# A change to a kernel

A Trainium2 kernel in Tile for eight cores. Each change is traced through the code before it is run; then its result is given, and at the end why.

## The inputs

From the reference program:

~~~python
D_MODEL = 1024
BATCH = 1
SEQ = 1024
DEPTH = 1
HEAD_DIM = 64
FOX_HEADS = 8
DIL_GROUPS = ((128, 1), (512, 4), (2048, 16))
DIL_HEADS_PER_GROUP = 4
DIL_HEADS = DIL_HEADS_PER_GROUP * len(DIL_GROUPS)
D_FF = 4 * D_MODEL
ROPE_THETA = 500000.0
ROPE_DIM = HEAD_DIM // 4
Q_BLOCK = 128
EPS = 1e-6
NEG_INF = -1e30
FOX_W = FOX_HEADS * HEAD_DIM
DIL_W = DIL_HEADS * HEAD_DIM
DIL_OUT_W = DIL_HEADS_PER_GROUP * HEAD_DIM
IN_SPLIT_SIZES = (FOX_W, FOX_W, FOX_W, FOX_HEADS, DIL_W, DIL_W, DIL_W, D_MODEL, D_MODEL)
D_IN = sum(IN_SPLIT_SIZES)
kernel_name = 'hybrid_fox_dilated_gated_block'
_drawn_inputs = setup_float32
def setup_float32(seed: int = 0) -> dict:
    key = jax.random.key(0)
    ks = jax.random.split(key, 12)
    f32 = jnp.float32
    def nrm(k, shape, fan_in):
        return jax.random.normal(k, shape, f32) * (fan_in ** -0.5)
    return {
        'x': jax.random.normal(ks[0], (BATCH, SEQ, D_MODEL), f32),
        'norm_attn_g': 1.0 + 0.02 * jax.random.normal(ks[1], (DEPTH, D_MODEL), f32),
        'w_in': nrm(ks[2], (DEPTH, D_MODEL, D_IN), D_MODEL),
        'b_forget': 2.0 + 0.5 * jax.random.normal(ks[3], (DEPTH, FOX_HEADS), f32),
        'w_branch_a': nrm(ks[4], (DEPTH, FOX_W, D_MODEL), FOX_W),
        'w_branch_b': nrm(ks[5], (DEPTH, DIL_OUT_W, D_MODEL), DIL_OUT_W),
        'w_out': nrm(ks[6], (DEPTH, D_MODEL, D_MODEL), D_MODEL),
        'norm_mlp_g': 1.0 + 0.02 * jax.random.normal(ks[7], (DEPTH, D_MODEL), f32),
        'w_up': nrm(ks[8], (DEPTH, D_MODEL, D_FF), D_MODEL),
        'w_down': nrm(ks[9], (DEPTH, D_FF, D_MODEL), D_FF),
        'norm_final_g': 1.0 + 0.02 * jax.random.normal(ks[10], (D_MODEL,), f32),
    }
def setup_float32(seed=0):
    import zlib
    import numpy as np
    out = dict(_drawn_inputs(seed))
    spreads = {}
    factors = {'norm_attn_g': 6.822, 'norm_mlp_g': 8.932, 'norm_final_g': 8.483}
    for name, (base, spread) in spreads.items():
        noise = np.random.default_rng([zlib.crc32(name.encode()), seed]).standard_normal(out[name].shape)
        drawn = base * np.exp(spread * noise) if base else spread * noise
        out[name] = __import__('jax').numpy.asarray(drawn.astype(out[name].dtype))
    for name, factor in factors.items():
        out[name] = (out[name] * factor).astype(out[name].dtype)
    return out
def setup_inputs():
    return {k: jnp.asarray(v).astype(jnp.bfloat16) for k, v in setup_float32(0).items()}
~~~

## The kernel

This version passes the check below.

~~~python
import numpy as np
import concourse.bass as bass
from concourse import mybir
F32 = mybir.dt.float32
BF16 = mybir.dt.bfloat16
F16 = mybir.dt.float16
ACT = mybir.ActivationFunctionType
ALU = mybir.AluOpType
AX = mybir.AxisListType
NEG = -1.0e30
EPS = 1e-6
NW = 15
GROUPS = [list(range(8))]
def input_shard_spec():
    return {}
def _np_bf16():
    import ml_dtypes
    return ml_dtypes.bfloat16
def _tables():
    i = np.arange(128)
    tau = np.where(i < 64, 2 * i, 2 * (i - 64) + 1)
    m = np.arange(128)
    out = {}
    out["ident"] = np.eye(128)
    ok = tau[None, :] <= tau[:, None]
    out["fS"] = np.where(ok, 0, NEG)
    out["fT"] = np.where(ok.T, 0, NEG)
    d = m[:, None] - m[None, :]
    g2 = [np.where((d % 8 == 0) & (d + 128 * j >= 0), 0, NEG) for j in (3, 2, 1, 0)]
    g1 = [np.where((d % 2 == 0) & (d + 128 * j >= 0) & (d + 128 * j <= 256), 0, NEG) for j in (0, 1, 2)]
    MS, MT = [], []
    for p in range(2):
        g0 = {}
        for e in (-1, 0, 1):
            diff = (2 * m + p)[:, None] - (128 * e + tau)[None, :]
            g0[e] = np.where((diff >= 0) & (diff <= 128), 0, NEG)
        blocks = g2 + [g0[0], g0[1], g1[0], g1[1], g0[-1], g1[2]]
        MS.append(np.concatenate(blocks, 1))
        MT.append(np.concatenate([b.T for b in blocks], 1))
    out["MS"] = np.stack(MS)
    out["MT"] = np.stack(MT)
    inv = np.power(np.float32(500000.0), -np.arange(8, dtype=np.float32) * 2.0 / 16)
    def cs(t):
        a = (t.astype(np.float32)[..., None] * inv).astype(np.float32)
        c, s_ = np.cos(a), np.sin(a)
        return np.concatenate([c, c, s_, s_], -1).astype(np.float32)
    ropeA = cs(128 * np.arange(8)[None, :] + tau[:, None]).reshape(128, 256)
    ropeB = np.stack([cs(2 * (128 * np.arange(4)[None, :] + m[:, None]) + p).reshape(128, 128) for p in range(2)])
    tri = (tau[:, None] <= tau[None, :]).astype(np.float32)
    return out, np.concatenate([tri, np.ones((128, 128), np.float32), ropeA], 1), ropeB
def kernel(tc, ins, outs):
    nc = tc.nc
    x = ins["x"]
    w_in = ins["w_in"][0].rearrange("(k p) c -> p k c", p=128)
    wa_d = ins["w_branch_a"][0].rearrange("(k p) c -> p k c", p=128)
    wb_d = ins["w_branch_b"][0].rearrange("(k p) c -> p k c", p=128)
    wo_d = ins["w_out"][0].rearrange("(k p) c -> p k c", p=128)
    wu_d = ins["w_up"][0].rearrange("(k p) c -> p k c", p=128)
    wd_d = ins["w_down"][0].rearrange("(k p) c -> p k c", p=128)
    out = outs[0]
    bf = _np_bf16()
    tabs, tri_np, ropeB_np = _tables()
    inl = {k: nc.inline_tensor(np.ascontiguousarray(v.astype(bf)), name="tb_" + k) for k, v in tabs.items()}
    inl_tri = nc.inline_tensor(np.ascontiguousarray(tri_np.astype(np.float32)), name="tb_tri")
    inl_rb = nc.inline_tensor(np.ascontiguousarray(ropeB_np), name="tb_ropeb")
    from contextlib import ExitStack
    st = ExitStack()
    with st:
        cst = st.enter_context(tc.sbuf_pool(name="cst", bufs=1))
        wk = st.enter_context(tc.sbuf_pool(name="wk", bufs=1))
        w8 = st.enter_context(tc.sbuf_pool(name="w8", bufs=NW))
        ps = st.enter_context(tc.psum_pool(name="ps", bufs=2))
        def P(name, shape=(128, 512), dt=F32):
            return ps.tile(list(shape), dt, name=name, tag="p", bufs=6)
        def PO(name, shape=(128, 512), dt=F32):
            return ps.tile(list(shape), dt, name=name, tag="po", bufs=2)
        def slot(name, shape, dt=BF16):
            return w8.tile(list(shape), dt, name=name, tag="w")
        ld = nc.sync.dma_start
        xt = []
        def load_x(R):
            t = xs_[R // 4][:, R % 4, :]
            xv = x[0, R * 128:(R + 1) * 128, :].rearrange("(i w) d -> w i d", w=2)
            for w in range(2):
                ld(out=t[w * 64:(w + 1) * 64, :], in_=xv[w])
            xt.append(t)
        nc.scalar.preload_act_table_set("natural_log_exp_and_others")
        xs_ = [slot("xA", [128, 4, 1024]), slot("xB", [128, 4, 1024])]
        load_x(0)
        g1v = cst.tile([128, 8], BF16, name="g1v")
        ld(out=g1v[:], in_=ins["norm_attn_g"][0].rearrange("(k p) -> p k", p=128))
        ident = cst.tile([128, 128], BF16, name="ident")
        ld(out=ident[:], in_=inl["ident"][:, :])
        load_x(1)
        pid = nc.sync.partition_id()
        par = pid % 2
        hj = pid // 2
        f64 = pid * 64
        j64 = hj * 64
        QB, KB, VB = 1544, 2312, 3080
        GA = 3848
        WA = slot("WA", [128, 8, 336])
        WB = slot("WB", [128, 8, 448])
        def lw(t, c, off, n=64):
            ld(out=t[:, :, c:c + n], in_=w_in[:, :, bass.ds(off, n)], allow_slow_non_contiguous=True)
        lw(WA, 0, j64 + VB)
        lw(WA, 64, f64 + 1024)
        lw(WA, 128, j64 + KB)
        lw(WA, 192, pid + 1536, 1)
        bfor = cst.tile([128, 1], BF16, name="bfor")
        ld(out=bfor[:], in_=ins["b_forget"][0:1, bass.ds(pid, 1)].to_broadcast([128, 1]))
        load_x(2)
        load_x(3)
        lw(WA, 208, f64)
        lw(WA, 272, f64 + 512)
        load_x(4)
        load_x(5)
        hTa = slot("hTa", [128, 4, 1024], F16)
        hTb = slot("hTb", [128, 4, 1024], F16)
        hown = slot("hown", [128, 8, 512], F16)
        def hk(k):
            return (hTa if k < 4 else hTb)[:, k % 4, :]
        idh = cst.tile([128, 128], F16, name="idh")
        nc.vector.tensor_copy(idh[:], ident[:])
        nhalf = cst.tile([128, 1], F32, name="nhalf")
        nc.vector.memset(nhalf[:], -0.5)
        qf = cst.tile([128, 1024], F16, name="qf")
        kf = cst.tile([128, 1024], F16, name="kf")
        qD = cst.tile([128, 3, 512], F16, name="qD")
        k0 = cst.tile([128, 1024], F16, name="k0")
        k1 = cst.tile([128, 512], F16, name="k1")
        k2 = cst.tile([128, 512], F16, name="k2")
        aA = cst.tile([128, 8, 216], F16, name="aA")
        aB = cst.tile([128, 4, 450], F16, name="aB")
        F4 = cst.tile([128, 8, 4], F16, name="F4")
        xrA = wk.tile([128, 8, 16], F32, name="xrA")
        xrB = wk.tile([128, 4, 5, 16], F32, name="xrB")
        zf = wk.tile([128, 8], F32, name="zf")
        one8 = wk.tile([128, 8], F32, name="one8")
        G = nc.gpsimd
        def memsets(i):
            if i == 0:
                G.memset(aA[:].rearrange("p r (a c) -> p r a c", a=3)[:, :, 0:2, 64:65], 1.0)
                G.memset(aB[:, :, 384:385], 1.0)
                G.memset(aB[:, :, 449:450], 1.0)
                G.memset(F4[:, :, 0:1], 64.0)
                G.memset(one8[:], 1.0)
            elif i == 1:
                G.memset(qf[64:128, :], 0.0)
            elif i == 2:
                G.memset(qf[64:68, :], 64.0)
            elif i == 3:
                G.memset(qf[64:65, :], 0.0)
            elif i == 4:
                G.memset(kf[64:128, :], 0.0)
            elif i == 5:
                G.memset(k0[64:128, :], 0.0)
                G.memset(k0[64:65, :], 64.0)
            elif i == 6:
                for t in (k1, k2):
                    G.memset(t[64:128, :], 0.0)
                    G.memset(t[64:65, :], 64.0)
            else:
                G.memset(qD[64:128], 0.0)
        wd = []
        def load_wd(i):
            n_, c = i // 4, i % 4
            t = slot("wd%d" % i, [128, 8, 512])
            ld(out=t[:], in_=wd_d[:, c * 8:(c + 1) * 8, n_ * 512:(n_ + 1) * 512])
            wd.append(t)
        def norm_tile(R):
            t = xt[R]
            ss = wk.tile([128, 1], F32, name="ss", tag="ss", bufs=4)
            junk = wk.tile([128, 1024], BF16, name="junk", tag="junk", bufs=2)
            nc.scalar.activation(junk[:], t[:], ACT.Square, accum_out=ss[:])
            r = wk.tile([128, 1], F32, name="rs", tag="rs", bufs=4)
            nc.vector.tensor_scalar(ss[:], ss[:], 1.0 / 1024, EPS, ALU.mult, ALU.add)
            G.tensor_tensor(r[:], ss[:], nhalf[:], ALU.pow)
            dg = wk.tile([128, 128], F16, name="dg", tag="dg", bufs=3)
            nc.vector.tensor_scalar(dg[:], ident[:], r[:], None, ALU.mult)
            pa, pb = P("pxa", (128, 4, 128)), P("pxb", (128, 4, 128))
            for k in range(8):
                nc.tensor.matmul((pa if k < 4 else pb)[:, k % 4, :], t[:, k * 128:(k + 1) * 128], dg[:], start=True, stop=True)
            cols = slice(R * 128, (R + 1) * 128)
            nc.vector.tensor_tensor(hTa[:, :, cols], pa[:], g1v[:, 0:4].unsqueeze(2).to_broadcast([128, 4, 128]), ALU.mult)
            nc.scalar.activation(hTb[:, 3, cols], pb[:, 3, :], ACT.Copy, scale=g1f[:, 7:8])
            nc.vector.tensor_tensor(hTb[:, 0:3, cols], pb[:, 0:3, :], g1v[:, 4:7].unsqueeze(2).to_broadcast([128, 3, 128]), ALU.mult)
            G.tensor_copy(hown[:, 0:4, R * 64:(R + 1) * 64], hTa[:, :, bass.ds(pv * 64 + R * 128, 64)])
            G.tensor_copy(hown[:, 4:8, R * 64:(R + 1) * 64], hTb[:, :, bass.ds(pv * 64 + R * 128, 64)])
        g1f = cst.tile([128, 8], F32, name="g1f")
        nc.vector.tensor_copy(g1f[:], g1v[:])
        def projA(R):
            pA = P("pA")
            for k in range(8):
                nc.tensor.matmul(pA[:, 0:193], hk(k)[:, R * 128:(R + 1) * 128], WA[:, k, 0:193], start=(k == 0), stop=(k == 7))
            nc.scalar.copy(aA[:, R, :].rearrange("p (a c) -> p a c", a=3)[:, :, 0:64], pA[:, 0:192].rearrange("p (a c) -> p a c", a=3))
            nc.vector.tensor_copy(xrA[:, R, :], pA[:, 128:144])
            nc.vector.tensor_scalar(zf[:, R:R + 1], pA[:, 192:193], bfor[:], None, ALU.add)
        def projQK(h):
            pq = P("pq")
            for k in range(8):
                nc.tensor.matmul(pq[:], WA[:, k, 208:336], hk(k)[:, h * 512:(h + 1) * 512], start=(k == 0), stop=(k == 7))
            nc.scalar.mul(qf[0:64, h * 512:(h + 1) * 512], pq[0:64, :], 0.125)
            nc.vector.tensor_copy(kf[0:64, h * 512:(h + 1) * 512], pq[64:128, :])
        for i, o_ in enumerate((QB, QB + 256, QB + 512, KB + 256, KB + 512, VB + 256, VB + 512)):
            lw(WB, i * 64, j64 + o_)
        load_x(6)
        load_x(7)
        pv = nc.gpsimd.partition_id() % 2
        rB = cst.tile([128, 4, 32], F32, name="rB")
        ld(out=rB[:].rearrange("p a b -> p (a b)"), in_=inl_rb[bass.ds(par, 1), :, :].rearrange("o p c -> (o p) c"))
        tri = cst.tile([128, 512], F32, name="tri")
        ld(out=tri[:], in_=inl_tri[:, :])
        def rope(xr, cos, sin, o1, o2, shp, nm, lo, hi):
            A_ = wk.tile(shp, F32, name="rpA" + nm)
            B_ = wk.tile(shp, F32, name="rpB" + nm)
            G.tensor_tensor(A_[:], xr, cos, ALU.mult)
            G.tensor_tensor(B_[:], xr, sin, ALU.mult)
            G.tensor_tensor(o1, lo(A_), hi(B_), ALU.subtract)
            G.tensor_tensor(o2, hi(A_), lo(B_), ALU.add)
        def projB(b):
            pB = [None]
            def part(k0_, k1_):
                if k0_ == 0:
                    pB[0] = P("pB")
                for k in range(k0_, k1_):
                    nc.tensor.matmul(pB[0][:, 0:448], hown[:, k, b * 128:(b + 1) * 128], WB[:, k, :], start=(k == 0), stop=(k == 7))
                if k1_ == 8:
                    nc.scalar.copy(aB[:, b, 0:384], pB[0][:, 0:384])
                    nc.vector.tensor_copy(aB[:, b, 385:449], pB[0][:, 384:448])
                    nc.vector.tensor_copy(xrB[:, b], pB[0][:, 0:320].rearrange("p (h d) -> p h d", d=64)[:, :, 0:16])
                    qk = aB[:, b, 0:320].rearrange("p (h d) -> p h d", d=64)
                    rope(xrB[:, b], rB[:, b, 0:16].unsqueeze(1).to_broadcast([128, 5, 16]),
                         rB[:, b, 16:32].unsqueeze(1).to_broadcast([128, 5, 16]),
                         qk[:, :, 0:8], qk[:, :, 8:16], [128, 5, 16], "b", lambda t: t[:, :, 0:8], lambda t: t[:, :, 8:16])
            return [lambda: part(0, 4), lambda: part(4, 8)]
        fillB = [projB(b) for b in range(4)]
        for R in range(8):
            norm_tile(R)
            memsets(R)
            if R >= 1:
                projA(R - 1)
            if R == 4:
                projQK(0)
            if R >= 6:
                for f in fillB[R - 6]:
                    f()
        fS = cst.tile([128, 128], BF16, name="fS")
        fT = cst.tile([128, 128], BF16, name="fT")
        ld(out=fS[:], in_=inl["fS"][:, :])
        ld(out=fT[:], in_=inl["fT"][:, :])
        MS = cst.tile([128, 1280], BF16, name="MS")
        MT = cst.tile([128, 1280], BF16, name="MT")
        ld(out=MS[:], in_=inl["MS"][bass.ds(par, 1), :, :].rearrange("o p c -> (o p) c"))
        ld(out=MT[:], in_=inl["MT"][bass.ds(par, 1), :, :].rearrange("o p c -> (o p) c"))
        wgb = slot("wgb", [128, 4096])
        wg = wgb[:, 0:2048].rearrange("p (k c) -> p k c", c=256)
        wb = wgb[:, 2048:4096].rearrange("p (k c) -> p k c", c=1024)
        for i in range(2):
            ld(out=wg[:, :, i * 128:(i + 1) * 128], in_=w_in[:, :, bass.ds(pid * 128 + (GA + i * 1024), 128)])
        xo = cst.tile([128, 1024], BF16, name="xo")
        xv = x[0, bass.ds(pid * 128, 128), :].rearrange("(i w) d -> w i d", w=2)
        for w in range(2):
            ld(out=xo[w * 64:(w + 1) * 64, :], in_=xv[w])
        wa = slot("wa", [128, 4, 1024])
        ld(out=wa[:], in_=wa_d)
        ld(out=wb, in_=wb_d)
        wo = []
        for n_ in range(2):
            t = slot("wo%d" % n_, [128, 8, 512])
            ld(out=t[:], in_=wo_d[:, :, n_ * 512:(n_ + 1) * 512])
            wo.append(t)
        g2v = cst.tile([128, 8], BF16, name="g2v")
        ld(out=g2v[:], in_=ins["norm_mlp_g"][0].rearrange("(k p) -> p k", p=128))
        gfv = cst.tile([128, 1024], BF16, name="gfv")
        ld(out=gfv[:], in_=ins["norm_final_g"][:].unsqueeze(0).to_broadcast([128, 1024]))
        wu = []
        def load_wu(c):
            t = slot("wu%d" % c, [128, 8, 512])
            ld(out=t[:], in_=wu_d[:, :, c * 512:(c + 1) * 512])
            wu.append(t)
        for c in range(4):
            load_wu(c)
        projA(7)
        az = wk.tile([128, 8], F32, name="az")
        nc.vector.tensor_scalar(az[:], zf[:], -1.0, None, ALU.mult)
        nc.vector.tensor_tensor(az[:], az[:], zf[:], ALU.min)
        nc.scalar.activation(az[:], az[:], ACT.Exp)
        nc.scalar.activation(az[:], az[:], ACT.Ln, bias=1.0)
        nc.scalar.preload_act_table_set("exp_and_others")
        lf = wk.tile([128, 8], F32, name="lf")
        nc.vector.scalar_tensor_tensor(lf[:], zf[:], 0.0, az[:], ALU.min, ALU.subtract)
        cs = wk.tile([128, 8], F32, name="cs")
        nc.vector.tensor_tensor_scan(cs[:], one8[:], lf[:], 0.0, ALU.mult, ALU.add)
        nc.vector.tensor_tensor(cs[:], cs[:], lf[:], ALU.subtract)
        for f in fillB[2]:
            f()
        projQK(1)
        load_wu(4)
        load_wu(5)
        load_wu(6)
        pF = PO("pF")
        nc.tensor.matmul(pF[:, 0:8], tri[:, 0:128], lf[:], start=True, stop=False)
        nc.tensor.matmul(pF[:, 0:8], tri[:, 128:256], cs[:], start=False, stop=True)
        nF = wk.tile([128, 8], F32, name="nF")
        nc.vector.tensor_scalar(nF[:], pF[:, 0:8], -1.0 / 64, None, ALU.mult)
        for i in range(3):
            nc.vector.tensor_copy(F4[:, :, 1 + i], nF[:])
            if i < 2:
                nc.vector.tensor_tensor(nF[:], nF[:], F4[:, :, 1 + i], ALU.subtract)
        for f in fillB[3]:
            f()
        for h in range(2):
            pr = P("pr")
            for b in range(4):
                nc.tensor.matmul(pr[64:68, b * 128:(b + 1) * 128], F4[:, h * 4 + b, :], idh[:], start=True, stop=True)
            (nc.scalar.copy if h else nc.vector.tensor_copy)(kf[64:68, h * 512:(h + 1) * 512], pr[64:68, :])
        rA = tri[:, 256:512].rearrange("p (r c) -> p r c", c=32)
        rope(xrA[:], rA[:, :, 0:16], rA[:, :, 16:32], aA[:, :, 144:152], aA[:, :, 152:160], [128, 8, 16], "a",
             lambda t: t[:, :, 0:8], lambda t: t[:, :, 8:16])
        fill = []
        def trK0():
            pt0 = P("pt0", (128, 1024), F16)
            for R in range(8):
                nc.tensor.transpose(pt0[0:64, R * 128:(R + 1) * 128], aA[:, R, 144:208], idh[:])
            nc.scalar.copy(k0[0:64, :], pt0[0:64, :])
        def trB1():
            pt1 = P("pt1", (128, 1024), F16)
            for b in range(4):
                nc.tensor.transpose(pt1[:, b * 128:(b + 1) * 128], aB[:, b, 0:128], idh[:])
                nc.tensor.transpose(pt1[:, 512 + b * 128:512 + (b + 1) * 128], aB[:, b, 128:256], idh[:])
            nc.scalar.mul(qD[0:64, 0, :], pt1[0:64, 0:512], 0.125)
            nc.vector.tensor_scalar(qD[0:64, 1, :], pt1[64:128, 0:512], 0.125, None, ALU.mult)
            nc.scalar.mul(qD[0:64, 2, :], pt1[0:64, 512:1024], 0.125)
            nc.vector.tensor_copy(k1[0:64, :], pt1[64:128, 512:1024])
        def trB2():
            pt2 = P("pt2", (128, 1024), F16)
            for b in range(4):
                nc.tensor.transpose(pt2[0:64, b * 128:(b + 1) * 128], aB[:, b, 256:320], idh[:])
            nc.vector.tensor_copy(k2[0:64, :], pt2[0:64, 0:512])
        gS = cst.tile([128, 8, 256], F16, name="gS")
        def gates(a, h):
            pg = [None]
            def part(k0_, k1_):
                if k0_ == 0:
                    pg[0] = P("pg")
                for k in range(k0_, k1_):
                    nc.tensor.matmul(pg[0][:], wg[:, k, a * 128:(a + 1) * 128], hk(k)[:, h * 512:(h + 1) * 512], start=(k == 0), stop=(k == 7))
                if k1_ == 8:
                    nc.scalar.activation(gS[:, h * 4:h * 4 + 4, a * 128:(a + 1) * 128], pg[0][:].rearrange("p (s t) -> p s t", s=4), ACT.Tanh, scale=0.5)
            return [lambda: part(0, 4), lambda: part(4, 8)]
        for a in range(2):
            for h in range(2):
                fill += gates(a, h)
        def run_fill(n):
            for _ in range(min(n, len(fill))):
                fill.pop(0)()
        po_cur = {}
        oF = cst.tile([64, 1024], BF16, name="oF")
        oD = cst.tile([64, 512], BF16, name="oD")
        def put_mrow(mx, q_ap, ncol):
            negm = wk.tile([128, 1], F16, name="negm", tag="negm", bufs=4)
            if ncol == 1:
                nc.vector.tensor_scalar(negm[:], mx[:, 0:1], -1.0 / 64, None, ALU.mult)
            elif ncol == 2:
                nc.vector.tensor_scalar(negm[:], mx[:, 0:1], mx[:, 1:2], -1.0 / 64, ALU.max, ALU.mult)
            else:
                nc.vector.tensor_scalar(mx[:, 0:1], mx[:, 0:1], mx[:, 1:2], None, ALU.max)
                nc.vector.tensor_scalar(negm[:], mx[:, 0:1], mx[:, 2:3], -1.0 / 64, ALU.max, ALU.mult)
            return negm
        class Fox:
            def __init__(self, b):
                self.b = b
            def s(self):
                b = self.b
                n = 128 * (b + 1)
                mx = wk.tile([128, 4], F32, name="mx", tag="mx", bufs=4)
                nb_ = 0
                for c0 in range(0, n, 512):
                    w_ = min(512, n - c0)
                    t = P("sf")
                    last = c0 + w_ == n
                    nc.tensor.matmul(t[:, 0:w_], qf[:, b * 128:(b + 1) * 128], kf[:, c0:c0 + w_], start=True, stop=not last)
                    if last:
                        nc.tensor.matmul(t[:, w_ - 128:w_], ident[:], fS[:], start=False, stop=True)
                    nc.vector.reduce_max(mx[:, nb_:nb_ + 1], t[:, 0:w_], axis=AX.X)
                    nb_ += 1
                self.negm = put_mrow(mx, None, nb_)
            def m(self):
                pm = P("pm")
                nc.tensor.matmul(pm[64:65, 0:128], self.negm[:], idh[:], start=True, stop=True)
                nc.scalar.copy(qf[64:65, self.b * 128:(self.b + 1) * 128], pm[64:65, 0:128])
            def t(self):
                b = self.b
                self.p = []
                for c0 in range(0, b + 1, 4):
                    e = min(c0 + 4, b + 1)
                    t = P("sTf")
                    for kt in range(c0, e):
                        o_ = t[:, (kt - c0) * 128:(kt - c0 + 1) * 128]
                        nc.tensor.matmul(o_, kf[:, kt * 128:(kt + 1) * 128], qf[:, b * 128:(b + 1) * 128], start=True, stop=kt != b)
                        if kt == b:
                            nc.tensor.matmul(o_, ident[:], fT[:], start=False, stop=True)
                    pT = wk.tile([128, 512], BF16, name="pT", tag="pT", bufs=8)
                    nc.scalar.activation(pT[:, 0:(e - c0) * 128], t[:, 0:(e - c0) * 128], ACT.Exp)
                    self.p.append(pT)
            def v(self):
                b = self.b
                po = PO("poF", (128, 65))
                for kt in range(b + 1):
                    nc.tensor.matmul(po[:], self.p[kt // 4][:, (kt % 4) * 128:(kt % 4 + 1) * 128], aA[:, kt, 72:137],
                                     start=(kt == 0), stop=(kt == b))
                fin_o(po, oF[:, b * 128:(b + 1) * 128])
        def fin_o(po, dst):
            rc = wk.tile([128, 1], F32, name="rc1", tag="rc1", bufs=4)
            nc.vector.reciprocal(rc[:], po[:, 64:65])
            ot = wk.tile([128, 64], BF16, name="ot", tag="ot", bufs=4)
            nc.vector.tensor_scalar(ot[:], po[:, 0:64], rc[:], None, ALU.mult)
            pt = P("pto", (128, 1024), BF16)
            nc.tensor.transpose(pt[0:64, 0:128], ot[:], ident[:])
            nc.vector.tensor_copy(dst, pt[0:64, 0:128])
        class Dil:
            def __init__(self, b):
                self.b = b
                g2 = [(k2, (b - j) * 128, 2, aB[:, b - j, 385:450]) for j in range(b, -1, -1)]
                g0 = {e: (k0, (2 * b + e) * 128, 0, aA[:, 2 * b + e, 0:65]) for e in (-1, 0, 1) if 2 * b + e >= 0}
                g1 = {j: (k1, (b - j) * 128, 1, aB[:, b - j, 320:385]) for j in range(min(b, 2) + 1)}
                it = g2 + [g0[0], g0[1], g1[0]]
                if b >= 1:
                    it += [g1[1], g0[-1]]
                if b >= 2:
                    it += [g1[2]]
                self.it = it
                self.m0 = (3 - b) * 128
            def chunks(self):
                for c0 in range(0, len(self.it), 4):
                    yield c0, self.it[c0:c0 + 4]
            def s(self):
                b = self.b
                mx = wk.tile([128, 4], F32, name="mx", tag="mx", bufs=4)
                nb_ = 0
                for c0, its in self.chunks():
                    t = P("sd")
                    w_ = 128 * len(its)
                    for i, (kk, ko, g, vv) in enumerate(its):
                        nc.tensor.matmul(t[:, i * 128:(i + 1) * 128], qD[:, g, b * 128:(b + 1) * 128], kk[:, ko:ko + 128], start=True, stop=True)
                    jk = wk.tile([128, 512], BF16, name="jk", tag="junk", bufs=2)
                    nc.vector.tensor_tensor_reduce(jk[:, 0:w_], t[:, 0:w_], MS[:, self.m0 + c0 * 128:self.m0 + c0 * 128 + w_], 1.0, -3.0e38,
                                                   ALU.add, ALU.max, accum_out=mx[:, nb_:nb_ + 1])
                    nb_ += 1
                self.negm = put_mrow(mx, None, nb_)
            def m(self):
                pm = P("pmD")
                nc.tensor.matmul(pm[64:65, 0:128], self.negm[:], idh[:], start=True, stop=True)
                nc.scalar.copy(qD[64:65, :, self.b * 128:(self.b + 1) * 128], pm[64:65, 0:128].unsqueeze(1).to_broadcast([1, 3, 128]))
            def t(self):
                b = self.b
                self.p = []
                for c0, its in self.chunks():
                    t = P("sTd")
                    w_ = 128 * len(its)
                    for i, (kk, ko, g, vv) in enumerate(its):
                        mo = self.m0 + (c0 + i) * 128
                        nc.tensor.matmul(t[:, i * 128:(i + 1) * 128], kk[:, ko:ko + 128], qD[:, g, b * 128:(b + 1) * 128],
                                         start=True, stop=False)
                        nc.tensor.matmul(t[:, i * 128:(i + 1) * 128], ident[:], MT[:, mo:mo + 128], start=False, stop=True)
                    pT = wk.tile([128, 512], BF16, name="pT", tag="pT", bufs=8)
                    nc.scalar.activation(pT[:, 0:w_], t[:, 0:w_], ACT.Exp)
                    self.p.append(pT)
            def v(self):
                b = self.b
                po = PO("poD", (128, 65))
                n = len(self.it)
                for i, (kk, ko, g, vv) in enumerate(self.it):
                    nc.tensor.matmul(po[:], self.p[i // 4][:, (i % 4) * 128:(i % 4 + 1) * 128], vv, start=(i == 0), stop=(i == n - 1))
                fin_o(po, oD[:, b * 128:(b + 1) * 128])
        def a2a(dst, src):
            with tc.collective(replica_groups=GROUPS, shared_outs=[dst], sems=1) as cc:
                (recv,) = cc.sems
                cc.remote_dma_broadcast_einops(dst, src, remote_sem=recv, rearrange="R p S f -> S p R f")
                cc.wait_inc(recv, 16, acquire=[dst])
        gR = cst.tile([128, 8, 256], F16, name="gR")
        rF = cst.tile([64, 8, 128], BF16, name="rF")
        rD = cst.tile([64, 8, 64], BF16, name="rD")
        trK0()
        trB1()
        trB2()
        items = [Fox(b) for b in range(8)] + [Dil(b) for b in (3, 2, 1, 0)]
        N_ = len(items)
        sent_g = [False]
        for i in range(N_ + 3):
            if i < N_:
                items[i].s()
            if 2 <= i < N_ + 2:
                items[i - 2].t()
            if 1 <= i < N_ + 1:
                run_fill(1)
                items[i - 1].m()
            if 3 <= i:
                items[i - 3].v()
            run_fill(1)
            if i == 10:
                a2a(rF[:], oF[:].rearrange("p (s f) -> p s f", s=8))
            if not fill and not sent_g[0]:
                sent_g[0] = True
                a2a(gR[:], gS[:])
        a2a(rD[:], oD[:].rearrange("p (s f) -> p s f", s=8))
        run_fill(99)
        load_wu(7)
        for i in range(3):
            load_wd(i)
        pkF = wk.tile([128, 4, 128], BF16, name="pkF")
        rFv = rF[:].rearrange("p (i a) f -> p i a f", a=2)
        nc.scalar.copy(pkF[0:64], rFv[:, :, 0])
        nc.vector.tensor_copy(pkF[64:128], rFv[:, :, 1])
        m1 = wk.tile([128, 8, 128], F32, name="m1", tag="f4", bufs=2)
        mixT = wk.tile([128, 8, 128], BF16, name="mixT", tag="xt", bufs=3)
        ya = []
        for h in range(2):
            t = P("ya", (128, 4, 128))
            for r in range(4):
                c = (h * 4 + r) * 128
                for k in range(4):
                    nc.tensor.matmul(t[:, r, :], wa[:, k, c:c + 128], pkF[:, k, :], start=(k == 0), stop=(k == 3))
            hs = slice(h * 4, h * 4 + 4)
            nc.vector.scalar_tensor_tensor(m1[:, hs], gR[:, hs, 0:128], 1.0, t[:], ALU.add, ALU.mult)
        pkD = wk.tile([128, 2, 128], BF16, name="pkD")
        rDv = rD[:].rearrange("p (i a w) f -> p i a w f", a=2, w=2)
        pkDv = pkD[:].rearrange("p i (w f) -> p i w f", w=2)
        for i in range(2):
            nc.scalar.copy(pkDv[0:64, i], rDv[:, i, 0])
            nc.vector.tensor_copy(pkDv[64:128, i], rDv[:, i, 1])
        m2 = wk.tile([128, 8, 128], F32, name="m2", tag="f4", bufs=2)
        for h in range(2):
            t = P("yb", (128, 4, 128))
            for r in range(4):
                c = (h * 4 + r) * 128
                for k in range(2):
                    nc.tensor.matmul(t[:, r, :], wb[:, k, c:c + 128], pkD[:, k, :], start=(k == 0), stop=(k == 1))
            hs = slice(h * 4, h * 4 + 4)
            nc.vector.scalar_tensor_tensor(m2[:, hs], gR[:, hs, 128:256], 1.0, t[:], ALU.add, ALU.mult)
            nc.vector.tensor_tensor(mixT[:, hs], m1[:, hs], m2[:, hs], ALU.add)
        load_wd(3)
        id2 = cst.tile([128, 128], BF16, name="id2")
        nc.vector.tensor_scalar(id2[:], ident[:], 2.0, None, ALU.mult)
        x1g = wk.tile([128, 8, 128], BF16, name="x1g", tag="xt", bufs=3)
        x1h = wk.tile([128, 8, 128], F16, name="x1h", tag="xt", bufs=3)
        pos = [PO("pw", (128, 4, 128)) for _ in range(2)]
        for r in range(8):
            t = pos[r // 4]
            nc.tensor.matmul(t[:, r % 4, :], xo[:, r * 128:(r + 1) * 128], id2[:], start=True, stop=False)
            for k in range(8):
                nc.tensor.matmul(t[:, r % 4, :], wo[r // 4][:, k, (r % 4) * 128:(r % 4 + 1) * 128], mixT[:, k, :], start=False, stop=(k == 7))
        g2h = cst.tile([128, 8], F32, name="g2h")
        nc.vector.tensor_scalar(g2h[:], g2v[:], 0.5, None, ALU.mult)
        for h in range(2):
            hs = slice(h * 4, h * 4 + 4)
            nc.vector.tensor_tensor(x1g[:, hs], pos[h][:], g2h[:, hs].unsqueeze(2).to_broadcast([128, 4, 128]), ALU.mult)
            nc.scalar.mul(x1h[:, hs], pos[h][:], 0.5)
        for i in range(4, 7):
            load_wd(i)
        uT = slot("uT", [128, 32, 128])
        x1t = wk.tile([128, 1024], F32, name="x1t", tag="f4", bufs=2)
        ss2 = wk.tile([128, 1], F32, name="ss2")
        r2 = wk.tile([128, 1], F32, name="r2")
        for c in range(8):
            pu = P("pu", (128, 4, 128))
            for f in range(4):
                for k in range(8):
                    nc.tensor.matmul(pu[:, f, :], wu[c][:, k, f * 128:(f + 1) * 128], x1g[:, k, :], start=(k == 0), stop=(k == 7))
            ur = wk.tile([128, 4, 128], F32, name="ur", tag="rc", bufs=2)
            nc.scalar.activation(ur[:], pu[:], ACT.Relu)
            nc.vector.tensor_tensor(uT[:, c * 4:c * 4 + 4, :], ur[:], ur[:], ALU.mult)
            if c == 1:
                load_wd(7)
                pt = P("ptx", (128, 1024), F16)
                for r in range(8):
                    nc.tensor.transpose(pt[:, r * 128:(r + 1) * 128], x1h[:, r, :], idh[:])
                nc.vector.tensor_copy(x1t[:], pt[:])
                junk = wk.tile([128, 1024], BF16, name="junk", tag="junk", bufs=2)
                nc.scalar.activation(junk[:], x1t[:], ACT.Square, accum_out=ss2[:])
                nc.vector.tensor_scalar(ss2[:], ss2[:], 1.0 / 1024, EPS, ALU.mult, ALU.add)
                nc.vector.reciprocal(r2[:], ss2[:])
        ally0 = slot("ally0", [128, 8, 512])
        ally1 = slot("ally1", [128, 8, 512])
        rall = cst.tile([128, 8, 1], F32, name="rall")
        ss3 = wk.tile([128, 3], F32, name="ss3")
        r3 = wk.tile([128, 1], F32, name="r3")
        sd = wk.tile([128, 1024], BF16, name="sd", tag="xt", bufs=3)
        x2 = wk.tile([128, 1024], F32, name="x2", tag="f4", bufs=2)
        pieces = [(0, 512), (512, 256), (768, 256)]
        dsts = [ally0[:], ally1[:].rearrange("p r c -> p (r c)")[:, 0:2048].rearrange("p (r c) -> p r c", r=8),
                ally1[:].rearrange("p r c -> p (r c)")[:, 2048:4096].rearrange("p (r c) -> p r c", r=8)]
        with tc.collective(replica_groups=GROUPS, shared_outs=[ally0[:], ally1[:], rall[:]], sems=4) as cc:
            sems = cc.sems
            for j, (c0, w_) in enumerate(pieces):
                pd = P("pd")
                for f in range(32):
                    t = wd[(c0 // 512) * 4 + f // 8]
                    nc.tensor.matmul(pd[:, 0:w_], uT[:, f, :], t[:, f % 8, c0 % 512:c0 % 512 + w_], start=(f == 0), stop=(f == 31))
                nc.vector.scalar_tensor_tensor(x2[:, c0:c0 + w_], pd[:, 0:w_], r2[:], x1t[:, c0:c0 + w_], ALU.mult, ALU.add)
                junk = wk.tile([128, 1024], BF16, name="junk", tag="junk", bufs=2)
                nc.scalar.activation(junk[:, 0:w_], x2[:, c0:c0 + w_], ACT.Square, accum_out=ss3[:, j:j + 1])
                nc.vector.tensor_tensor(sd[:, c0:c0 + w_], x2[:, c0:c0 + w_], gfv[:, c0:c0 + w_], ALU.mult)
                if j == 2:
                    nc.vector.tensor_scalar(ss3[:, 0:1], ss3[:, 0:1], ss3[:, 1:2], ss3[:, 2:3], ALU.add, ALU.add)
                    nc.vector.tensor_scalar(ss3[:, 0:1], ss3[:, 0:1], 1.0 / 1024, EPS, ALU.mult, ALU.add)
                    G.tensor_tensor(r3[:], ss3[:, 0:1], nhalf[:], ALU.pow)
                cc.remote_dma_broadcast_einops(dsts[j], sd[:, c0:c0 + w_], remote_sem=sems[j], repeat="R p f -> S p R f")
            cc.remote_dma_broadcast_einops(rall[:], r3[:], remote_sem=sems[3], repeat="R p f -> S p R f")
            for j in range(3):
                cc.wait_inc(sems[j], 16, acquire=[dsts[j]])
            cc.wait_inc(sems[3], 16, acquire=[rall[:]])
        ov = out[0].rearrange("(s i w) d -> w i s d", i=64, w=2)
        ys = [slot("y0", [128, 4, 1024]), slot("y1", [128, 4, 1024])]
        for R in range(8):
            y = ys[R // 4][:, R % 4, :]
            rs = rall[:, R, :]
            nc.vector.tensor_scalar(y[:, 0:512], ally0[:, R, :], rs, None, ALU.mult)
            nc.scalar.activation(y[:, 512:768], dsts[1][:, R, :], ACT.Copy, scale=rs)
            nc.scalar.activation(y[:, 768:1024], dsts[2][:, R, :], ACT.Copy, scale=rs)
            if R % 2 == 1:
                for w in range(2):
                    ld(out=ov[w][:, R - 1:R + 1, :], in_=ys[R // 4][w * 64:(w + 1) * 64, R % 4 - 1:R % 4 + 1, :])
~~~

## The check

Each version is built for the chip and then run in the instruction-level simulator with its race detector on. The run must end, and the outputs must be finite and agree with the reference within bounds. A version can fail by a data race, a semaphore race, a deadlock, NaN or inf, wrong values, a read of memory that it has not written, or a refusal by the build. The simulator fills memory that was never written with NaN and refuses most reads of bytes that still belong to an earlier tile. Tile gives a tile its slot at its first write; tiles of one tag take their slots in the order in which the code first writes them, while other ready work may be reordered; a deadlock over slots is found when the kernel is built.

## Change 1, to the kernel above

~~~diff
--- before.py
+++ after.py
@@ -77,21 +77,23 @@
         def slot(name, shape, dt=BF16):
             return w8.tile(list(shape), dt, name=name, tag="w")
         ld = nc.sync.dma_start
+        st.enter_context(tc.manual_schedule())
         xt = []
-        def load_x(R):
-            t = xs_[R // 4][:, R % 4, :]
-            xv = x[0, R * 128:(R + 1) * 128, :].rearrange("(i w) d -> w i d", w=2)
+        def load_x(R, n=1):
+            xv = x[0, R * 128:(R + n) * 128, :].rearrange("(r i w) d -> w i r d", w=2, i=64)
             for w in range(2):
-                ld(out=t[w * 64:(w + 1) * 64, :], in_=xv[w])
-            xt.append(t)
+                ld(out=xs_[R // 4][w * 64:(w + 1) * 64, R % 4:R % 4 + n, :], in_=xv[w])
+            for q in range(R, R + n):
+                xt.append(xs_[q // 4][:, q % 4, :])
         nc.scalar.preload_act_table_set("natural_log_exp_and_others")
         xs_ = [slot("xA", [128, 4, 1024]), slot("xB", [128, 4, 1024])]
         load_x(0)
+        ident = cst.tile([128, 128], BF16, name="ident")
+        ld(out=ident[:], in_=inl["ident"][:, :])
         g1v = cst.tile([128, 8], BF16, name="g1v")
         ld(out=g1v[:], in_=ins["norm_attn_g"][0].rearrange("(k p) -> p k", p=128))
-        ident = cst.tile([128, 128], BF16, name="ident")
-        ld(out=ident[:], in_=inl["ident"][:, :])
         load_x(1)
+        load_x(2, 2)
         pid = nc.sync.partition_id()
         par = pid % 2
         hj = pid // 2
@@ -109,12 +111,10 @@
         lw(WA, 192, pid + 1536, 1)
         bfor = cst.tile([128, 1], BF16, name="bfor")
         ld(out=bfor[:], in_=ins["b_forget"][0:1, bass.ds(pid, 1)].to_broadcast([128, 1]))
-        load_x(2)
-        load_x(3)
         lw(WA, 208, f64)
         lw(WA, 272, f64 + 512)
-        load_x(4)
-        load_x(5)
+        load_x(4, 2)
+        load_x(6, 2)
         hTa = slot("hTa", [128, 4, 1024], F16)
         hTb = slot("hTb", [128, 4, 1024], F16)
         hown = slot("hown", [128, 8, 512], F16)
@@ -133,7 +133,7 @@
         aA = cst.tile([128, 8, 216], F16, name="aA")
         aB = cst.tile([128, 4, 450], F16, name="aB")
         F4 = cst.tile([128, 8, 4], F16, name="F4")
-        xrA = wk.tile([128, 8, 16], F32, name="xrA")
+        xrA = wk.tile([128, 8, 65], F32, name="xrA")
         xrB = wk.tile([128, 4, 5, 16], F32, name="xrB")
         zf = wk.tile([128, 8], F32, name="zf")
         one8 = wk.tile([128, 8], F32, name="one8")
@@ -168,23 +168,27 @@
             t = slot("wd%d" % i, [128, 8, 512])
             ld(out=t[:], in_=wd_d[:, c * 8:(c + 1) * 8, n_ * 512:(n_ + 1) * 512])
             wd.append(t)
-        def norm_tile(R):
-            t = xt[R]
+        dgs = {}
+        def stats(R):
             ss = wk.tile([128, 1], F32, name="ss", tag="ss", bufs=4)
             junk = wk.tile([128, 1024], BF16, name="junk", tag="junk", bufs=2)
-            nc.scalar.activation(junk[:], t[:], ACT.Square, accum_out=ss[:])
-            r = wk.tile([128, 1], F32, name="rs", tag="rs", bufs=4)
-            nc.vector.tensor_scalar(ss[:], ss[:], 1.0 / 1024, EPS, ALU.mult, ALU.add)
-            G.tensor_tensor(r[:], ss[:], nhalf[:], ALU.pow)
+            nc.scalar.activation(junk[:], xt[R], ACT.Square, accum_out=ss[:])
+            rr = wk.tile([128, 1], F32, name="rs", tag="rs", bufs=4)
+            G.tensor_scalar(ss[:], ss[:], 1.0 / 1024, EPS, ALU.mult, ALU.add)
+            G.tensor_tensor(rr[:], ss[:], nhalf[:], ALU.pow)
             dg = wk.tile([128, 128], F16, name="dg", tag="dg", bufs=3)
-            nc.vector.tensor_scalar(dg[:], ident[:], r[:], None, ALU.mult)
+            G.tensor_scalar(dg[:], ident[:], rr[:], None, ALU.mult)
+            dgs[R] = dg
+        def flip(R):
+            t, dg = xt[R], dgs[R]
             pa, pb = P("pxa", (128, 4, 128)), P("pxb", (128, 4, 128))
             for k in range(8):
                 nc.tensor.matmul((pa if k < 4 else pb)[:, k % 4, :], t[:, k * 128:(k + 1) * 128], dg[:], start=True, stop=True)
             cols = slice(R * 128, (R + 1) * 128)
+            nc.scalar.activation(hTb[:, 3, cols], pb[:, 3, :], ACT.Copy, scale=g1f[:, 7:8])
             nc.vector.tensor_tensor(hTa[:, :, cols], pa[:], g1v[:, 0:4].unsqueeze(2).to_broadcast([128, 4, 128]), ALU.mult)
-            nc.scalar.activation(hTb[:, 3, cols], pb[:, 3, :], ACT.Copy, scale=g1f[:, 7:8])
             nc.vector.tensor_tensor(hTb[:, 0:3, cols], pb[:, 0:3, :], g1v[:, 4:7].unsqueeze(2).to_broadcast([128, 3, 128]), ALU.mult)
+        def owncopy(R):
             G.tensor_copy(hown[:, 0:4, R * 64:(R + 1) * 64], hTa[:, :, bass.ds(pv * 64 + R * 128, 64)])
             G.tensor_copy(hown[:, 4:8, R * 64:(R + 1) * 64], hTb[:, :, bass.ds(pv * 64 + R * 128, 64)])
         g1f = cst.tile([128, 8], F32, name="g1f")
@@ -194,8 +198,7 @@
             for k in range(8):
                 nc.tensor.matmul(pA[:, 0:193], hk(k)[:, R * 128:(R + 1) * 128], WA[:, k, 0:193], start=(k == 0), stop=(k == 7))
             nc.scalar.copy(aA[:, R, :].rearrange("p (a c) -> p a c", a=3)[:, :, 0:64], pA[:, 0:192].rearrange("p (a c) -> p a c", a=3))
-            nc.vector.tensor_copy(xrA[:, R, :], pA[:, 128:144])
-            nc.vector.tensor_scalar(zf[:, R:R + 1], pA[:, 192:193], bfor[:], None, ALU.add)
+            nc.vector.tensor_copy(xrA[:, R, :], pA[:, 128:193])
         def projQK(h):
             pq = P("pq")
             for k in range(8):
@@ -204,8 +207,6 @@
             nc.vector.tensor_copy(kf[0:64, h * 512:(h + 1) * 512], pq[64:128, :])
         for i, o_ in enumerate((QB, QB + 256, QB + 512, KB + 256, KB + 512, VB + 256, VB + 512)):
             lw(WB, i * 64, j64 + o_)
-        load_x(6)
-        load_x(7)
         pv = nc.gpsimd.partition_id() % 2
         rB = cst.tile([128, 4, 32], F32, name="rB")
         ld(out=rB[:].rearrange("p a b -> p (a b)"), in_=inl_rb[bass.ds(par, 1), :, :].rearrange("o p c -> (o p) c"))
@@ -235,16 +236,25 @@
                          qk[:, :, 0:8], qk[:, :, 8:16], [128, 5, 16], "b", lambda t: t[:, :, 0:8], lambda t: t[:, :, 8:16])
             return [lambda: part(0, 4), lambda: part(4, 8)]
         fillB = [projB(b) for b in range(4)]
-        for R in range(8):
-            norm_tile(R)
-            memsets(R)
-            if R >= 1:
-                projA(R - 1)
+        stats(0)
+        stats(1)
+        flip(0)
+        memsets(0)
+        flip(1)
+        for R in range(7):
+            if R + 2 < 8:
+                stats(R + 2)
+            projA(R)
+            if R + 2 < 8:
+                flip(R + 2)
+            owncopy(R)
+            memsets(R + 1)
             if R == 4:
                 projQK(0)
-            if R >= 6:
-                for f in fillB[R - 6]:
+            if R >= 5:
+                for f in fillB[R - 5]:
                     f()
+        owncopy(7)
         fS = cst.tile([128, 128], BF16, name="fS")
         fT = cst.tile([128, 128], BF16, name="fT")
         ld(out=fS[:], in_=inl["fS"][:, :])
@@ -283,6 +293,7 @@
             load_wu(c)
         projA(7)
         az = wk.tile([128, 8], F32, name="az")
+        nc.vector.tensor_scalar(zf[:].unsqueeze(2), xrA[:, :, 64:65], bfor[:], None, ALU.add)
         nc.vector.tensor_scalar(az[:], zf[:], -1.0, None, ALU.mult)
         nc.vector.tensor_tensor(az[:], az[:], zf[:], ALU.min)
         nc.scalar.activation(az[:], az[:], ACT.Exp)
@@ -316,7 +327,7 @@
                 nc.tensor.matmul(pr[64:68, b * 128:(b + 1) * 128], F4[:, h * 4 + b, :], idh[:], start=True, stop=True)
             (nc.scalar.copy if h else nc.vector.tensor_copy)(kf[64:68, h * 512:(h + 1) * 512], pr[64:68, :])
         rA = tri[:, 256:512].rearrange("p (r c) -> p r c", c=32)
-        rope(xrA[:], rA[:, :, 0:16], rA[:, :, 16:32], aA[:, :, 144:152], aA[:, :, 152:160], [128, 8, 16], "a",
+        rope(xrA[:, :, 0:16], rA[:, :, 0:16], rA[:, :, 16:32], aA[:, :, 144:152], aA[:, :, 152:160], [128, 8, 16], "a",
              lambda t: t[:, :, 0:8], lambda t: t[:, :, 8:16])
         fill = []
         def trK0():
@@ -410,15 +421,17 @@
                 for kt in range(b + 1):
                     nc.tensor.matmul(po[:], self.p[kt // 4][:, (kt % 4) * 128:(kt % 4 + 1) * 128], aA[:, kt, 72:137],
                                      start=(kt == 0), stop=(kt == b))
-                fin_o(po, oF[:, b * 128:(b + 1) * 128])
+                self.f = fin_o(po, oF[:, b * 128:(b + 1) * 128])
         def fin_o(po, dst):
             rc = wk.tile([128, 1], F32, name="rc1", tag="rc1", bufs=4)
             nc.vector.reciprocal(rc[:], po[:, 64:65])
             ot = wk.tile([128, 64], BF16, name="ot", tag="ot", bufs=4)
             nc.vector.tensor_scalar(ot[:], po[:, 0:64], rc[:], None, ALU.mult)
-            pt = P("pto", (128, 1024), BF16)
-            nc.tensor.transpose(pt[0:64, 0:128], ot[:], ident[:])
-            nc.vector.tensor_copy(dst, pt[0:64, 0:128])
+            def f():
+                pt = P("pto", (128, 1024), BF16)
+                nc.tensor.transpose(pt[0:64, 0:128], ot[:], ident[:])
+                nc.vector.tensor_copy(dst, pt[0:64, 0:128])
+            return f
         class Dil:
             def __init__(self, b):
                 self.b = b
@@ -473,7 +486,7 @@
                 n = len(self.it)
                 for i, (kk, ko, g, vv) in enumerate(self.it):
                     nc.tensor.matmul(po[:], self.p[i // 4][:, (i % 4) * 128:(i % 4 + 1) * 128], vv, start=(i == 0), stop=(i == n - 1))
-                fin_o(po, oD[:, b * 128:(b + 1) * 128])
+                self.f = fin_o(po, oD[:, b * 128:(b + 1) * 128])
         def a2a(dst, src):
             with tc.collective(replica_groups=GROUPS, shared_outs=[dst], sems=1) as cc:
                 (recv,) = cc.sems
@@ -482,30 +495,28 @@
         gR = cst.tile([128, 8, 256], F16, name="gR")
         rF = cst.tile([64, 8, 128], BF16, name="rF")
         rD = cst.tile([64, 8, 64], BF16, name="rD")
-        trK0()
-        trB1()
-        trB2()
+        fill = [trK0, trB1, trB2] + fill
         items = [Fox(b) for b in range(8)] + [Dil(b) for b in (3, 2, 1, 0)]
         N_ = len(items)
-        sent_g = [False]
-        for i in range(N_ + 3):
+        for i in range(N_ + 4):
             if i < N_:
                 items[i].s()
             if 2 <= i < N_ + 2:
                 items[i - 2].t()
+            run_fill(1)
+            if 4 <= i:
+                items[i - 4].f()
+            if i == 11:
+                a2a(gR[:], gS[:])
+                a2a(rF[:], oF[:].rearrange("p (s f) -> p s f", s=8))
             if 1 <= i < N_ + 1:
-                run_fill(1)
                 items[i - 1].m()
-            if 3 <= i:
+            if 3 <= i < N_ + 3:
                 items[i - 3].v()
             run_fill(1)
             if i == 10:
-                a2a(rF[:], oF[:].rearrange("p (s f) -> p s f", s=8))
-            if not fill and not sent_g[0]:
-                sent_g[0] = True
-                a2a(gR[:], gS[:])
+                run_fill(99)
         a2a(rD[:], oD[:].rearrange("p (s f) -> p s f", s=8))
-        run_fill(99)
         load_wu(7)
         for i in range(3):
             load_wd(i)
~~~

### Trace

1. Hunks in order.
 - `tc.manual_schedule()` is entered; `load_x(R, n)` loads one or two row blocks per DMA into `xA`/`xB`; `ident` loads before `g1v`, and the x loads move earlier.
 - `xrA` grows from [128,8,16] to [128,8,65] F32.
 - `norm_tile` splits into `stats` (ACT Square, three Pool ops), `flip` (PE, DVE, ACT) and `owncopy` (Pool).
 - `projA` copies `pA[:, 128:193]`; `zf` is formed once, after `projA(7)`.
 - The first loop runs two tiles ahead; `rope` reads `xrA[:, :, 0:16]`.
 - `fin_o` returns a closure holding the transpose.
 - `trK0`, `trB1`, `trB2` become fills; the attention loop runs `N_ + 4` trips; both early a2a calls move to i == 11.

2. `load_x`. The source `"(r i w) d -> w i r d"` with w=2, i=64 gives r = n, so `xv[w]` is [64, n, 1024]. The destination `xs_[R // 4][w*64:(w+1)*64, R % 4:R % 4 + n, :]` has the same shape. Calls are (0,1), (1,1), (2,2), (4,2), (6,2): blocks 0..7 once each, none crossing from `xA` to `xB`. `xt` gets eight entries in order. The row order in each block (partition w*64+i holds row 2i+w) is unchanged.

3. New Pool operands. `G.tensor_scalar(ss...)` works on F32 in SBUF; `G.tensor_scalar(dg[:], ident[:], rr[:], ...)` reads bf16 SBUF with an F32 [128,1] scalar and writes F16 SBUF. No PSUM is touched, so the Trainium skill's GPSIMD rule (no PSUM access) is kept. Each Pool op reads partitions its own core wrote, so the inter-core hazard on that page does not apply. `nhalf` and `ident` are written earlier.

4. First loop by hand. Before it: stats 0, 1, flip 0, 1. Trip R=0: stats(2), projA(0), flip(2), owncopy(0). R=4: stats(6), projA(4), flip(6), then `projQK(0)`, needing columns 0:512, from flips 0..3. R=5: stats(7), flip(7), owncopy(5), `fillB[0]`, needing `hown` columns 0:128 from owncopies 0, 1. R=6: no stats, projA(6), owncopy(6), `fillB[1]`. Then owncopy(7); `fillB[3]` comes after it. Memsets run 0, then 1..7: all eight, before their readers. `dg` has three buffers: stats(R+2) needs the slot of tile R-1, whose flip is already in program order. `ss` and `rs` (4), `junk` (2) close alike.

5. Can program order under manual scheduling trap a PSUM slot (tag "p", six)? In the first loop pxa/pxb pairs and one pA are produced and consumed in sequence. flip(2) may need a buffer of flip(0), whose readers are written earlier. ACT and DVE both read `pb` and `pA` in one bank; those tiles carry tracked dependencies, as any Tile access does. The slots close.

6. `xrA` and `zf`. Column 192 of `pA` is the forget logit; 192 - 128 = 64, so `xrA[:, :, 64:65]` is right. `zf[:].unsqueeze(2)` is [128,8,1], matching. `projA(7)` precedes the read; R=0..6 ran in the loop. The first reader of `zf` is the following `az` line. The rope slice still covers the first 16 key dims.

7. Space: `xrA` adds 8*49*4 = 1568 bytes per partition.
 - w8: 15*8192 = 122880.
 - cst, each tile padded to 32: seven small tiles 224; ident, idh, fS, fT, id2 1280; qf, kf, k0 6144; qD 3072; k1, k2 2048; aA 3456; aB 3616; F4 64; rB 512; tri 2048; MS, MT 5120; xo, gfv 4096; gS, gR 8192; oF, rF 4096; oD, rD 2048. Sum 46016.
 - wk: xrA 2080, xrB 1280, zf and one8 64, ss/rs/mx/negm/rc1 640, junk 4096, dg 768, rope 1664, az/lf/cs/nF 128, pT 8192, ot 512, pkF 1024, f4 8192, xt 6144, pkD 512, last scalars 128, rc 4096. Sum 39520.
 - Total 208416 against about 208 KiB (224 KiB less the 16 KiB scratch that the Trainium skill's SBUF page gives). About 4400 bytes remain.

8. Slots of tag "w". First writes: xA, WA, xB, WB, hTb, hTa, hown, wgb, wa, wo0, wo1, wu0..3: 15. wu4, wu5, wu6 can take xA, WA, xB, whose last readers (flip(3), projQK(1), flip(7)) are all written earlier. wu7 and wd0..2 take WB, hTb, hTa, hown after `fillB[3]` and the gates. wd3 follows the yb loop; wd4..6 follow the wo loop. uT is first written after the matmuls of wu0, wd7 after those of wu1. Every wait points backwards in the code.

9. Attention loop. Fill holds 3 + 8 = 11 closures, two per trip: i=0 trK0, trB1; i=1 trB2 and a first gate half; i=5 finishes the last half. Does an open `pg` starve tag "p"? Its halves straddle a trip boundary: at i=5, s takes two `sf` and t one `sTf`. With `pg` that is four of six, all consumed at once. Closed. Dil(3) starts at i=8, after k0, qD, k1, k2 exist.

10. Pipeline order for item j: s at j, m at j+1, t at j+2, v at j+3, f at j+4. In trip i, t(i-2) precedes v(i-3): at most 3+3 `pT` live of 8. `ot` lives one trip of four buffers; `po` is drained inside v. The last trip is i=15 with items[11].f(); v stops at i=14. So all of `oD` is written before its a2a.

11. Is `oF` complete at i == 11? items[7].f() is item i-4 and runs in that trip before the a2a lines. `gS` was complete at i=5. All cores run the two exchanges in the same order, so a wait for gR before sending rF forms no cycle. `gR` and `rF` are fresh cst tiles read only after the loop. How `collective` lowers under a manual schedule is not printed; the Trainium skill does not say.

12. Python scoping: `fill = [...] + fill` rebinds the variable `run_fill` closes over; `self.f` is set in `v` before use; `sent_g` has no remaining reader; `xt[R]` is already an access pattern.

13. Weighing: no read precedes its writer, no slot wait points forward, and the sum fits. The riskiest new access is the rF exchange reading `oF` after the delayed transposes; `items[i - 4].f()` before `if i == 11:` closes it. The residual risk is the manual schedule with slot waits. The forecast is that it passes.

Verdict before the run: it passes the check (chance of passing: 85 in 100).

### Result

The version passed the check.

## Why change 1 passed

A near version read memory that it had not written, or went out of bounds:

~~~text
concourse.bass_interp.WorkerFailure: Worker process crashed during simulation: 2 (exit code 1), 3 (exit code 1), 4 (exit code 1), 5 (exit code 1), 7 (exit code 1), 8 (exit code 1)
Worker 2 raised RuntimeError: Attempt to read data for sbuf tensor oF_634 (id: 99) accessed memory that's uninitialized
(The other workers' errors are in this exception's `raised`, and on stderr.)
~~~

From that version to this one:

~~~diff
--- before.py
+++ after.py
@@ -504,10 +504,10 @@
             if 2 <= i < N_ + 2:
                 items[i - 2].t()
+            run_fill(1)
+            if 4 <= i:
+                items[i - 4].f()
             if i == 11:
                 a2a(gR[:], gS[:])
                 a2a(rF[:], oF[:].rearrange("p (s f) -> p s f", s=8))
-            run_fill(1)
-            if 4 <= i:
-                items[i - 4].f()
             if 1 <= i < N_ + 1:
                 items[i - 1].m()
@@ -515,5 +515,5 @@
                 items[i - 3].v()
             run_fill(1)
-            if i == 11:
+            if i == 10:
                 run_fill(99)
         a2a(rD[:], oD[:].rearrange("p (s f) -> p s f", s=8))
~~~

The place that could break is the send of `oF`. `fin_o` now returns a closure, so `oF[:, b * 128:(b + 1) * 128]` is written only when `items[i - 4].f()` runs, one trip after `v`. For the last Fox item, 7, `v` runs at i = 10 and `f` at i = 11, the very trip of `a2a(rF[:], oF[:]...)`. Here `items[i - 4].f()` stands above `if i == 11:`, so all eight column blocks exist when the broadcast reads them.

The near version has both lines in that trip, in the other order. Its send reads `oF` while only `f` of items 0 to 6 stands before it, so columns 896:1024 have no writer above it. The message names `oF_634` as uninitialized; it does not name the columns, which are likely these. The rule comes from code and message: a read written above its producer has nothing to wait for, and the simulator refuses most reads of unwritten bytes, this send's among them.

Moving `run_fill(99)` between i = 11 and i = 10 matters to neither version: the 11 closures are used up at i = 5. The earlier kernel wrote `oF` inside `v` itself, so its send at i = 10, after `v`, was covered.

The trace in hindsight. The forecast was right. Step 11 decided it, with the schedule of step 10: `f` of item 7 runs at i = 11, above the send. Recounted and correct: 11 fills ending at i = 5, 208416 bytes with about 4400 left, at most six live `pT`, and 15 first slots.

Step 3, "Each Pool op reads partitions its own core wrote", is false: the first `G.tensor_scalar` reads `ss`, which `nc.scalar.activation` wrote through `accum_out`. Tile's tracking orders that read.

Step 11 left the collective's lowering under the manual schedule open; the pass shows that it held in the simulator, not how it lowers. On a chip: not run.

To carry over. When a change defers a producer into a closure run on a later trip, find the trip that runs the last closure, and check that its call stands above every line that reads the whole buffer in that trip.
